# A change to a kernel

A Trainium2 kernel in Tile. Each change is traced through the code before it is run; then its result is given, and at the end why.

## The inputs

From the reference program:

~~~python
D_MODEL = 1024
BATCH = 1
SEQ = 1024
DEPTH = 2
HEAD_DIM = 64
N_HEADS_TOTAL = D_MODEL // HEAD_DIM
N_MEM_HEADS = 4
N_MIX_HEADS = N_HEADS_TOTAL - N_MEM_HEADS
D_MIX = N_MIX_HEADS * HEAD_DIM
D_MEMQ = N_MEM_HEADS * HEAD_DIM
MEM_TOKENS = 256
D_FF = 2816
CONV_WIDTH = 3
ROPE_THETA = 10000.0
Q_BLOCK = 128
DILATED_BRANCHES = ((128, 1), (512, 4), (2048, 16))
N_MIXERS = 2
N_A_LAYERS = (DEPTH + 1) // 2
N_B_LAYERS = DEPTH // 2
FOX_IN = 3 * D_MIX + N_MIX_HEADS + D_MEMQ
DIL_IN = 3 * D_MIX + D_MEMQ
NORM_EPS = 1e-6
NEG = -1e30
kernel_name = 'hybrid_fox_dilated_memory_convffn'
_drawn_inputs = setup_inputs
def setup_inputs(seed: int = 0) -> dict:
    key = jax.random.key(seed)
    ks = jax.random.split(key, 16)
    f32 = jnp.float32
    nrm = lambda k, shape, scale: jax.random.normal(k, shape, f32) * scale
    forget_bias_init = 3.0
    return {
        'x': nrm(ks[0], (BATCH, SEQ, D_MODEL), 1.0),
        'mem': nrm(ks[1], (BATCH, MEM_TOKENS, D_MODEL), 1.0),
        'norm_mix': 1.0 + nrm(ks[2], (DEPTH, D_MODEL), 0.1),
        'norm_mem': 1.0 + nrm(ks[3], (DEPTH, D_MODEL), 0.1),
        'norm_ffn': 1.0 + nrm(ks[4], (DEPTH, D_MODEL), 0.1),
        'w_in_fox': nrm(ks[5], (N_A_LAYERS, D_MODEL, FOX_IN), D_MODEL ** -0.5),
        'b_forget': forget_bias_init + nrm(ks[6], (N_A_LAYERS, N_MIX_HEADS), 0.5),
        'w_in_dil': nrm(ks[7], (N_B_LAYERS, D_MODEL, DIL_IN), D_MODEL ** -0.5),
        'w_mem_kv': nrm(ks[8], (DEPTH, D_MODEL, 2 * D_MEMQ), D_MODEL ** -0.5),
        'w_out': nrm(ks[9], (DEPTH, D_MODEL, D_MODEL), D_MODEL ** -0.5),
        'w_up': nrm(ks[10], (DEPTH, D_MODEL, 2 * D_FF), D_MODEL ** -0.5),
        'conv_w': nrm(ks[11], (DEPTH, CONV_WIDTH, 2 * D_FF), CONV_WIDTH ** -0.5),
        'conv_b': nrm(ks[12], (DEPTH, 2 * D_FF), 0.02),
        'w_down': nrm(ks[13], (DEPTH, D_FF, D_MODEL), D_FF ** -0.5),
        'norm_final': 1.0 + nrm(ks[14], (D_MODEL,), 0.1),
    }
def setup_inputs(seed=0):
    import zlib
    import numpy as np
    out = dict(_drawn_inputs(seed))
    spreads = {}
    factors = {'norm_mem': 4.923, 'conv_b': 2.773}
    for name, (base, spread) in spreads.items():
        noise = np.random.default_rng([zlib.crc32(name.encode()), seed]).standard_normal(out[name].shape)
        drawn = base * np.exp(spread * noise) if base else spread * noise
        out[name] = __import__('jax').numpy.asarray(drawn.astype(out[name].dtype))
    for name, factor in factors.items():
        out[name] = (out[name] * factor).astype(out[name].dtype)
    return out
~~~

## The kernel

This version passes the check below. Parts that the changes do not touch are left out, as marked.

~~~python
import itertools
import concourse.bass as bass
from concourse import mybir
from concourse._compat import with_exitstack
F32 = mybir.dt.float32
R32 = mybir.dt.float32r
BF16 = mybir.dt.bfloat16
AF = mybir.ActivationFunctionType
ALU = mybir.AluOpType
AX = mybir.AxisListType
P = 128
T = 1024
KD = 8
NT = T // P
HT = 512
MT = 256
NMIX = 12
NPAIR = NMIX // 2
FFC = 22
GROUPS = [4, 4, 4, 4, 2, 4]
EPS = 1e-6
WC = 512
BIG = 3.0e38
@with_exitstack
def trunk(ctx, tc, a, out):
    nc = tc.nc
    sb = ctx.enter_context(tc.tile_pool(name="sb", bufs=1))
    pp = ctx.enter_context(tc.tile_pool(name="ps", bufs=1, space=bass.MemoryType.PSUM))
    dram = ctx.enter_context(tc.tile_pool(name="dram", bufs=1, space=bass.MemoryType.DRAM))
    def big(name, dt=R32):
        return sb.tile([P, 8, 2 * P], dt, tag="v", name=name, bufs=3)
    def qk(name, dt=R32):
        return sb.tile([P, T], dt, tag="qk", name=name, bufs=10)
    def ptt(name, shape, dt=R32):
        return sb.tile(shape, dt, tag="pt", name=name, bufs=6)
    def yt(name):
        return sb.tile([P, T], F32, tag="P", name=name, bufs=3)
    def tab(name):
        return sb.tile([P, T], F32, tag="tab", name=name, bufs=3)
    def sqt(name, dt=F32):
        return sb.tile([P, HT], dt, tag="sq", name=name, bufs=5)
    def small(name, w=4, tag="m", bufs=8):
        return sb.tile([P, w], F32, tag=tag, name=name, bufs=bufs)
    PS = pp.tile([P, 8, HT], F32, name="PS")
    BANKS = {"s": (0, 1, 2), "tp": (3, 4), "p": (5, 6), "o": (7,)}
    rot = {}
    busy = set()
    def bank_of(key, ids):
        while True:
            rot[key] = rot.get(key, -1) + 1
            b = ids[rot[key] % len(ids)]
            if b not in busy:
                rot["last"] = b
                return PS[:, b, :]
    def bank(tag):
        return bank_of(tag, BANKS[tag])
    def psp():
        return bank("p")
    ident = sb.tile([P, P], F32, name="ident")
    ones = sb.tile([P, P], F32, name="ones")
    identb = sb.tile([P, P], BF16, name="identb")
    trim = sb.tile([P, P], BF16, name="trim")
    gains = sb.tile([P, 7, KD], F32, name="gains")
    mhalf = sb.tile([P, 4], F32, name="mhalf")
    nc.vector.memset(ones, 1.0)
    nc.vector.memset(mhalf, -0.5)
    warm = small("warm")
    nc.scalar.activation(warm, mhalf, AF.Square)
    nc.scalar.dma_start(gains, a["gains"])
    nc.scalar.dma_start(ident, a["c_ident"])
    nc.scalar.dma_start(identb, a["c_identb"])
    nc.scalar.dma_start(trim, a["c_trim"])
    o_scr = [[dram.tile([P, T], F32, name=f"oscr{l}_{c}") for c in range(KD)] for l in range(2)]
    h_scr = [[dram.tile([P, HT], F32, name=f"hscr{c}_{h}") for h in range(2)] for c in range(KD)]
    hf_scr = [[[dram.tile([P, HT], F32, name=f"hfscr{l}_{c}_{h}") for h in range(2)] for c in range(KD)]
              for l in range(2)]
    g_scr = [[dram.tile([P, T], F32, name=f"gscr{l}_{j}") for j in range(FFC)] for l in range(2)]
    c_scr = dram.tile([NMIX, T], F32, name="cscr")
    def move(dst, src):
        nc.sync.dma_start(dst.bitcast(F32) if dst.dtype == R32 else dst,
                          src.bitcast(F32) if src.dtype == R32 else src)
    def load_w(src, cols=1024, home=None):
        hi = home("whi", [P, 1024]) if home else sb.tile([P, 1024], R32, tag="whi", name="whi", bufs=3)
        lo = home("wlo", [P, 1024]) if home else sb.tile([P, 1024], R32, tag="wlo", name="wlo", bufs=3)
        if isinstance(src, list):
            ends = list(itertools.accumulate(x.shape[-1] for x in src))
            parts = [(x, slice(e - x.shape[-1], e)) for x, e in zip(src, ends)]
        else:
            if len(src.shape) == 3:
                src = src.rearrange("p k n -> p (k n)")
            ws = [slice(c0, min(cols, c0 + WC)) for c0 in range(0, cols, WC)]
            parts = [(src[:, w], w) for w in ws]
        for part, w in parts:
            n = w.stop - w.start
            raw = sb.tile([P, WC], F32, tag="wraw", name="wraw", bufs=4)
            nc.sync.dma_start(raw[:, :n], part)
            nc.scalar.copy(hi[:, w], raw[:, :n])
            nc.gpsimd.tensor_tensor(lo[:, w], raw[:, :n], hi[:, w].bitcast(F32), op=ALU.subtract)
        return hi, lo
    def x_tiles(half):
        return (sb.tile([P, KD, HT], R32, tag=f"xh{half}", name=f"xh{half}"),
                sb.tile([P, KD, HT], R32, tag=f"xl{half}", name=f"xl{half}"))
    def norm_rb(acc, psum, n=4):
        return list(norm_stages(acc, psum, n))[-1]
    def norm_stages(acc, psum, n=4):
        st = psum()
        for t in range(n):
            nc.tensor.matmul(st[:, t:t + 1], lhsT=acc[:, t * P:(t + 1) * P], rhs=ones[:, 0:1], start=True, stop=True)
        ms = small("nms")
        nc.vector.tensor_scalar(ms[:, :n], st[:, :n], 1.0 / T, EPS, op0=ALU.mult, op1=ALU.add)
        rs = small("nrs")
        nc.gpsimd.tensor_tensor(rs[:, :n], ms[:, :n], mhalf[:, :n], op=ALU.pow)
        dg = sqt("dg").rearrange("p (n q) -> p n q", n=4)
        nc.vector.tensor_tensor(dg[:, :n, :], ident.unsqueeze(1).to_broadcast([P, n, P]),
                                rs[:, :n].unsqueeze(2).to_broadcast([P, n, P]), op=ALU.mult)
        yield None
        rb = psum()
        nc.tensor.matmul(rb[:, :n * P], lhsT=ones, rhs=dg[:, :n, :], start=True, stop=True)
        yield rb
    def square_acc(acc, h, first, sq=None):
        w = h.shape[-1]
        if first:
            nc.scalar.activation(acc[:, :w], h, AF.Square)
            return
        sq = (sq or sqt)("sq")
        nc.scalar.activation(sq[:, :w], h, AF.Square)
        nc.vector.tensor_tensor(acc[:, :w], acc[:, :w], sq[:, :w], op=ALU.add)
    def norm_split(h_k, rb, gi, hi, lo):
        for k in range(KD):
            w = h_k(k).shape[-1]
            xn = sqt("xn")
            nc.vector.scalar_tensor_tensor(xn[:, :w], h_k(k), gains[:, gi, k:k + 1], rb[:, :w],
                                           op0=ALU.mult, op1=ALU.mult)
            nc.scalar.copy(hi(k), xn[:, :w])
            eng = nc.gpsimd if k % 2 else nc.vector
            eng.tensor_tensor(lo(k), xn[:, :w], hi(k).bitcast(F32), op=ALU.subtract)
    def mm3g(ps, whi, wlo, xhi, xlo, nk, cost=0, first=True, last=True):
        b = rot.get("last")
        busy.add(b)
        for k in range(nk):
            nc.tensor.matmul(ps, lhsT=whi(k), rhs=xhi(k), start=(first and k == 0), stop=False)
            nc.tensor.matmul(ps, lhsT=whi(k), rhs=xlo(k), start=False, stop=False)
            nc.tensor.matmul(ps, lhsT=wlo(k), rhs=xhi(k), start=False, stop=(last and k == nk - 1))
            yield 3 * cost
        busy.discard(b)
    def run(g):
        for _ in g:
            pass
    def mm3(*args):
        run(mm3g(*args))
    def cols(w, n=P):
        return lambda k: w[:, k * n:(k + 1) * n]
    def put_v(dst, ps):
        s = ps.rearrange("p (h d) -> p h d", h=2)
        f = dst.rearrange("p h (s d) -> p (h s) d", s=2)
        dh = f[:, 0::3, :]
        nc.scalar.copy(dh, s)
        nc.vector.tensor_tensor(f[:, 1:3, :], s, dh.bitcast(F32), op=ALU.subtract)
    def mem_norm(l):
        four = lambda t: t.rearrange("p (k t) -> p k t", k=4)
        mh = [four(qk(f"mh{i}") if l == 0 else ptt(f"mh{i}", [P, T])) for i in range(2)]
        ml = [four(sb.tile([P, T], R32, tag="tab", name=f"ml{i}", bufs=3)) for i in range(2)]
        macc = sqt("macc")
        def rows(k):
            t = sqt("mT").rearrange("p (k t) -> p k t", k=2)
            nc.sync.dma_start(t, a["memT"][:, k:k + 2, :])
            return t
        for k in range(0, KD, 2):
            t = rows(k)
            for x in range(2):
                square_acc(macc, t[:, x, :], k + x == 0)
        yield
        for rb in norm_stages(macc, psp, 2):
            yield
        mhk, mlk = (lambda k: mh[k // 4][:, k % 4, :]), (lambda k: ml[k // 4][:, k % 4, :])
        for k in range(0, KD, 2):
            t = rows(k)
            for x in range(2):
                nc.vector.scalar_tensor_tensor(t[:, x, :], t[:, x, :], gains[:, 3 * l + 1, k + x:k + x + 1], rb[:, :MT],
                                               op0=ALU.mult, op1=ALU.mult)
            hi, lo = (m[k // 4][:, k % 4:k % 4 + 2, :] for m in (mh, ml))
            nc.scalar.copy(hi, t)
            (nc.gpsimd if k % 4 else nc.vector).tensor_tensor(lo, t, hi.bitcast(F32), op=ALU.subtract)
        MEM[l] = mhk, mlk
    def mem_kv(l, mhk, mlk, kms, vm):
        for c in range(2):
            hi, lo = load_w(a["wkm"][l, c])
            ps = psp()
            mm3(ps[:, :MT], cols(hi), cols(lo), mhk, mlk, KD)
            t = sqt("kmn", R32).rearrange("p (x t) -> p x t", x=2)
            nc.scalar.copy(t[:, 0, :], ps[:, :MT])
            nc.vector.tensor_tensor(t[:, 1, :], ps[:, :MT], t[:, 0, :].bitcast(F32), op=ALU.subtract)
            for half in range(2):
                src = t[half * 64:half * 64 + 64, :, :]
                move(kms[c][0:64, :, half, :], src)
                move(kms[c][64:128, :, half, :], src)
            yield
        ps = [bank("s") for _ in range(2)]
        for i in range(2):
            hi, lo = load_w(a["wvm"][l, i])
            for t in range(2):
                ts_ = slice(t * P, (t + 1) * P)
                mm3(ps[t][:, :256], lambda k: mhk(4 * i + k)[:, ts_], lambda k: mlk(4 * i + k)[:, ts_],
                    cols(hi, 256), cols(lo, 256), 4, 0, i == 0, i == 1)
            yield
        for t in range(2):
            for pr in range(2):
                put_v(vm[:, t, 2 * pr:2 * pr + 2, :], ps[t][:, pr * P:(pr + 1) * P])
    X = [None, None]
    MEM = {}
    NEXT = []
    O = {}
    H = {}
    HC = {}
    PART = {}
    KORD = list(range(NPAIR - 2)) + [NPAIR, NPAIR + 1, NPAIR - 2, NPAIR - 1]
    def h_tiles(half):
        if half == 0:
            t = [big("h0", F32).rearrange("p a b -> p (a b)").rearrange("p (n t) -> p n t", n=4) for _ in range(2)]
            H[0] = lambda n: t[n // 4][:, n % 4, :]
            HC[0] = lambda c: t[c // 2][:, 2 * (c % 2):2 * (c % 2) + 2, :]
        else:
            t = big("h1", F32).rearrange("p a b -> p (a b)").rearrange("p (n t) -> p n t", n=4)
            u = [yt("h1").rearrange("p (n t) -> p n t", n=2) for _ in range(2)]
            H[1] = lambda n: t[:, n, :] if n < 4 else u[n // 2 - 2][:, n % 2, :]
            HC[1] = lambda c: t[:, 2 * c:2 * c + 2, :] if c < 2 else u[c - 2]
    def load_h(l, n, half, dst=None):
        nc.sync.dma_start((dst or H[half])(n), a["xT"][:, n, half * HT:half * HT + HT] if l == 0 else h_scr[n][half])
    def load_o(l, half):
        if (l, half) in O:
            return O[l, half]
        oh, ol = O[l, half] = x_tiles(half)
        for c in KORD[:-1]:
            raw = sqt("oraw")
            nc.sync.dma_start(raw, o_scr[l][c][:, half * HT:half * HT + HT])
            nc.scalar.copy(oh[:, c, :], raw)
            nc.gpsimd.tensor_tensor(ol[:, c, :], raw, oh[:, c, :].bitcast(F32), op=ALU.subtract)
        return oh, ol
    def residual(ps, n, half, src=None):
        nc.vector.tensor_tensor(H[half](n), (src or H[half])(n), ps, op=ALU.add)
    def x_split(half, rb, gi):
        X[half] = x_tiles(half)
        xh, xl = X[half]
        norm_split(H[half], rb, gi, lambda k: xh[:, k, :], lambda k: xl[:, k, :])
    def out_rest(l, half, acc, psum, order):
        oh, ol = O[l, half]
        late = None
        whole = [n for kind, n in order if kind == "c"]
        ws = {whole[0]: load_w(a["wo"][l, whole[0]])}
        wl = load_w(a["wol"][l])
        yield
        for i, (kind, n) in enumerate(order):
            if kind == "f":
                hi, lo, ks = *wl, [(NPAIR - 1, n)]
            else:
                m = whole.index(n) + 1
# ... lines 257 to 272 left out
    TS = {}
    def t_tile(i):
        if i < 4:
            t = sb.tile([P, 2, 4, HT], R32, tag=("xh0", "xl0", "xh1", "xl1")[i], name=f"t{i}")
            TS[i] = lambda x, c: t[:, x, 2 * c:2 * c + 2, :]
        else:
            us = []
            for u in range(4):
                tag, n = (("qk", 10), (("whi", "wlo")[u % 2], 3), (("whi", "wlo", "tab", "tab")[u], 3))[i - 4]
                us.append(sb.tile([P, T], R32, tag=tag, name=f"t{i}", bufs=n).rearrange("p (k t) -> p k t", k=2))
            TS[i] = lambda x, c: us[2 * x + c]
        return TS[i]
    def t_k(i, x):
        return lambda k: TS[i](x, k // 2)[:, k % 2, :]
    def quarter(r, h, c):
        return HC[h](2 * r + c)
    SUM = {}
    def t_sum(i, c, a0, a1, op, dst=None):
        SUM[i, c] = yt("tsum").rearrange("p (k t) -> p k t", k=2) if dst is None else dst
        nc.vector.tensor_tensor(SUM[i, c], a0, a1, op=op)
    def t_cast(i, c):
        t = TS[i] if i in TS else t_tile(i)
        nc.scalar.copy(t(0, c), SUM[i, c])
    def t_rest(i, c):
        nc.vector.tensor_tensor(TS[i](1, c), SUM[i, c], TS[i](0, c).bitcast(F32), op=ALU.subtract)
    def norm_in_place(l, half, rb, order):
        for k in order:
            nc.vector.scalar_tensor_tensor(H[half](k), H[half](k), gains[:, 3 * l + 2, k:k + 1], rb,
                                           op0=ALU.mult, op1=ALU.mult)
    RB = {}
    def up_x0(l):
        TS.clear()
        for c in range(2):
            norm_in_place(l, 0, RB[l], (2 * c, 2 * c + 1))
            SUM[0, c] = quarter(0, 0, c)
            t_cast(0, c)
        yield
        for c in range(2):
            t_rest(0, c)
            yield
        norm_in_place(l, 0, RB[l], (4, 5))
        for c in range(2):
            t_sum(1, c, quarter(1, 0, c), quarter(0, 0, c), ALU.subtract)
            t_cast(1, c)
            if c == 0:
                norm_in_place(l, 0, RB[l], (6, 7))
            yield
            t_rest(1, c)
            yield
    def attention_phase(l):
        with tc.manual_schedule(engines={mybir.EngineType.PE}):
            if l == 0:
                z = small("z", NT * NMIX, "z", 1).rearrange("p (t h) -> p t h", t=NT)
                bfb = small("bfb", NMIX, "bfb", 1)
                nc.scalar.dma_start(bfb, a["bf"])
            vts = {}
            def proj_v(g):
                wf = (l == 0 and g == 0)
                n = 268 if wf else 256
                kb = 3 if wf else 4
                hl, tiles = [], []
                def half_of(half):
                    if half == 0:
                        if wf:
                            hl.extend(load_w(a["wvf"][:, 3 * i:min(3 * i + 3, KD), :], cols=n * min(3, KD - 3 * i))
                                      for i in range(3))
                        else:
                            hl.extend(load_w(a[f"wv{l}"][g, i]) for i in range(2))
                        tiles.extend(big("vt").rearrange("p t (h d) -> p t h d", h=2) for _ in range(2))
                        vts[2 * g], vts[2 * g + 1] = tiles
                    xh, xl = X[half]
                    for tt in range(4):
                        t = 4 * half + tt
                        ts_ = slice(tt * P, tt * P + P)
                        ps = psp()
                        yield from mm3g(ps[:, :n], lambda k: xh[:, k, ts_], lambda k: xl[:, k, ts_],
                                        lambda k: hl[k // kb][0][:, (k % kb) * n:(k % kb) * n + n],
                                        lambda k: hl[k // kb][1][:, (k % kb) * n:(k % kb) * n + n], KD, 113)
                        if wf:
                            nc.vector.tensor_tensor(z[:, t, :], ps[:, 256:268], bfb, op=ALU.add)
                        for pr in range(2):
                            put_v(tiles[pr][:, t, :, :], ps[:, pr * P:(pr + 1) * P])
                return half_of(0), half_of(1)
            def proj_fm(hl, half, rope):
                hi, lo = hl
                hs = slice(half * HT, half * HT + HT)
                xh, xl = X[half]
                ps = psp()
                yield from mm3g(ps, cols(hi), cols(lo), lambda k: xh[:, k, :], lambda k: xl[:, k, :], KD, 216)
                if not rope:
                    return ps, nc.vector
                q, qr, qs = sqt("ropeq"), sqt("roper"), sqt("ropeqs")
                nc.scalar.copy(qr, ps)
                nc.vector.tensor_tensor(q, ps, ropec[:, hs], op=ALU.mult)
                for b in range(4):
                    nc.sync.dma_start(qs[32 * b:32 * b + 32, :], qr[32 * (b ^ 1):32 * (b ^ 1) + 32, :])
                nc.gpsimd.tensor_tensor(qs, qs, ropes[:, hs], op=ALU.mult)
                nc.vector.tensor_tensor(q, q, qs, op=ALU.add)
                return q, nc.gpsimd
            def proj_q(wi, half, dst, rope):
                if half == 0:
                    dst["w" + str(wi)] = load_w(a[f"wq{l}"][wi])
                    dst["q"] = qk("qa"), qk("qb")
                src, eng = yield from proj_fm(dst["w" + str(wi)], half, rope)
                hs = slice(half * HT, half * HT + HT)
                for i, t in enumerate(dst["q"]):
                    r, o = slice(64 * i, 64 * i + 64), slice(64 - 64 * i, 128 - 64 * i)
                    nc.scalar.copy(t[r, hs], src[r, :])
                    eng.tensor_tensor(t[o, hs], src[r, :], t[r, hs].bitcast(F32), op=ALU.subtract)
            def proj_k(wi, half, dst, rope):
                if half == 0:
                    dst["w" + str(wi)] = load_w(a[f"wq{l}"][wi])
                    dst["k"], dst["kl"] = (qk("ka"), qk("kb")), (qk("kla"), qk("klb"))
                src, eng = yield from proj_fm(dst["w" + str(wi)], half, rope)
                hs = slice(half * HT, half * HT + HT)
                for i, (t, u) in enumerate(zip(dst["k"], dst["kl"])):
                    r, o = slice(64 * i, 64 * i + 64), slice(64 - 64 * i, 128 - 64 * i)
                    nc.scalar.copy(t[r, hs], src[r, :])
                    move(t[o, hs], t[r, hs])
                    eng.tensor_tensor(u[r, hs], src[r, :], t[r, hs].bitcast(F32), op=ALU.subtract)
                    move(u[o, hs], u[r, hs])
            ops = {p: {} for p in range(NPAIR)}
            def pair_q(p, half):
                return proj_q(2 + 2 * p, half, ops[p], l == 1)
            def pair_k(p, half):
                return proj_k(3 + 2 * p, half, ops[p], l == 1)
            def scores(y, m, qst, kst, klt, i, nk, bias, tri):
                qs = slice(i * P, (i + 1) * P)
                npc = (nk + HT - 1) // HT
                for pc in range(npc):
                    c0, c1 = pc * HT, min(nk, pc * HT + HT)
                    s = bank("s")
                    mask = tri and pc == npc - 1
                    sw = s[:, :c1 - c0]
                    nc.tensor.matmul(sw, lhsT=qst[:, qs], rhs=kst[:, c0:c1], start=True, stop=False)
                    nc.tensor.matmul(sw, lhsT=qst[:, qs], rhs=klt[:, c0:c1], start=False, stop=not mask)
                    if mask:
                        nc.tensor.matmul(s[:, c1 - c0 - P:c1 - c0], lhsT=identb, rhs=trim, start=False, stop=True)
# ... lines 411 to 418 left out
            def transpose_p(y, j0, nj, ph, pl):
                tp = bank("tp").rearrange("p (j q) -> p j q", j=4)
                for jj in range(nj):
                    j = j0 + jj
                    nc.tensor.transpose(tp[:, jj, :], y[:, j * P:(j + 1) * P], ident)
                nc.scalar.copy(ph, tp[:, :nj, :])
                nc.vector.tensor_tensor(pl, tp[:, :nj, :], ph.bitcast(F32), op=ALU.subtract)
            def fold(o, odd, c, half):
                rows = slice(64, 128) if odd else slice(0, 64)
                other = slice(0, 64) if odd else slice(64, 128)
                t = sqt("fold")
                nc.scalar.copy(t[rows, :], o[other, :])
                nc.vector.tensor_tensor(t[rows, :], o[rows, :], t[rows, :], op=ALU.add)
                if c == NPAIR - 1:
                    oh, ol = load_o(l, half)
                    nc.scalar.copy(oh[rows, c, :], t[rows, :])
                    nc.vector.tensor_tensor(ol[rows, c, :], t[rows, :], oh[rows, c, :].bitcast(F32), op=ALU.subtract)
                    return
                nc.sync.dma_start(o_scr[l][c][rows, half * HT:half * HT + HT], t[rows, :])
            def new_m():
                return small("m")
            def mem_attn(qms, kms, vm, fill):
                ys, pts = {}, {}
                seq = [(c, hh, i) for c in range(2) for hh in range(2) for i in range(NT // 2)]
                D = 1
                for s in range(len(seq) + D + 1):
# ... lines 445 to 486 left out
                    fill.go(.3)
            def out_part(half, rows):
                oh, ol = load_o(l, half)
                if half == 0:
# ... lines 491 to 503 left out
            def out_last():
                acc = sqt("acc")
                order = [("c", 6)] + [("f", n) for n in range(6)] + [("c", 7)]
                yield from out_rest(l, 0, acc, lambda: bank_of("fin", (0, 1, 2)), order)
                for rb in norm_stages(acc, psp):
                    if rb is not None:
                        RB[l] = rb
                    yield
            def forget():
# ... lines 513 to 530 left out
                for half in range(2):
                    ps = psp()
                    nt = 4 * half + 4
                    for t in range(nt):
                        c0 = max(t * P - half * HT, 0)
                        g0 = half * HT + c0 - t * P
                        nc.tensor.matmul(ps[:NMIX, c0:HT], lhsT=lf[:, t * NMIX:(t + 1) * NMIX],
                                         rhs=cu[:, g0:g0 + HT - c0], start=(t == 0), stop=(t == nt - 1))
                    nc.scalar.copy(crow[:NMIX, half * HT:half * HT + HT], ps[:NMIX, :])
                nc.sync.dma_start(c_scr, crow[:NMIX, :])
            class Fill:
                def __init__(self):
                    self.q, self.now, self.credit, self.rate = [], 0, 0.0, 0.0
                def add(self, gen, cst, dl, early=-1000, name=None):
                    self.q.append([gen, cst, dl, early, name])
                def at(self, now):
                    self.now, cum, self.rate = now, 0.0, 0.0
                    for it in self.q:
                        if it[3] > now:
                            break
                        cum += it[1]
                        self.rate = max(self.rate, cum / max(it[2] - now, 0.5))
                    self.credit = min(self.credit, 0.0)
                def go(self, frac):
                    self.credit += self.rate * frac
                    while self.credit > 0 and self.q and self.q[0][3] <= self.now:
                        self.step()
                def step(self):
                    cst = next(self.q[0][0], None)
                    if cst is None:
                        self.q.pop(0)
                    else:
                        self.credit -= cst
                        self.q[0][1] -= cst
                def need(self, name):
                    while any(it[4] == name for it in self.q):
                        self.step()
                def drain(self):
                    while self.q:
                        self.step()
            def x_load(half):
                hs = slice(half * HT, half * HT + HT)
                xs = []
                for k in range(0, KD, 2):
                    t = yt("xT") if half and k < 4 else ptt("xT", [P, T], F32)
                    t = t.rearrange("p (k t) -> p k t", k=2)
                    xs.append(t)
                    for kk in range(2):
                        nc.sync.dma_start(t[:, kk, :], a["xT"][:, k + kk, hs])
                return xs
            def x_norm(half, xs):
                acc = sqt("xacc")
                for k in range(KD):
                    square_acc(acc, xs[k // 2][:, k % 2, :], k == 0,
                               lambda name: sb.tile([P, HT], F32, tag="v", name=name, bufs=3))
                yield
                for rb in norm_stages(acc, psp):
                    yield
                X[half] = x_tiles(half)
                xh, xl = X[half]
                norm_split(lambda k: xs[k // 2][:, k % 2, :], rb, 0, lambda k: xh[:, k, :], lambda k: xl[:, k, :])
            none = iter(())
            xn = [none, none]
            if l == 0:
                run(mem_norm(0))
                xn[0] = x_norm(0, x_load(0))
                next(xn[0])
            vk = big("vk").rearrange("p a b -> p (a b)")
            km = yt("km").bitcast(R32)
            kms = [k.rearrange("p (x h t) -> p x h t", x=2, h=2) for k in (vk[:, T:], km)]
            vm = vk[:, :T].rearrange("p (t h d) -> p t h d", t=2, h=4)
            nx = NEXT[0] if l else none
            for i, _ in enumerate(mem_kv(l, *MEM[l], kms, vm)):
                if i:
                    next(xn[0], None)
                next(nx, None)
            run(nx)
            qmd = [{}, {}]
            for half in range(2):
                if l == 0 and half == 0:
                    xn[1] = x_norm(1, x_load(1))
                    next(xn[1])
                for c in range(2):
                    run(proj_q(c, half, qmd[c], False))
                    next(xn[1], None)
                run(xn[1])
            qms = [d["q"] for d in qmd]
            if l == 1:
                ropec, ropes, toep = tab("ropec"), tab("ropes"), tab("toep")
                nc.sync.dma_start(ropec, a["c_ropec"])
                nc.sync.dma_start(ropes, a["c_ropes"])
                nc.sync.dma_start(toep, a["c_toep"])
            fill = Fill()
            QK, V, OP = 24 * 216, 96 * 113, 21 * 216
            v0 = proj_v(0)
# ... lines 626 to 635 left out
            else:
# ... lines 637 to 640 left out
                fill.add(v0[1], V, 6, name=("vb", 0))
            mem_attn(qms, kms, vm, fill)
            while len(fill.q) > l:
                fill.step()
# ... lines 645 to 656 left out
            fill.add(out_part(1, 4), 4 * OP, 98, 84, "o1")
            seq = [(p, hh, i) for p in range(NPAIR) for hh in range(2) for i in range(NT)]
            st = {}
            D = 2
            def emit_s(s):
# ... lines 662 to 675 left out
            def emit_t(s):
                p, hh, i = seq[s]
                y = st.pop(("y", s))
                iw = slice((i % 2) * P, (i % 2 + 1) * P)
                for jb in range(i // 4 + 1):
                    key = ("pt", s // 2, jb)
                    if key not in st:
                        st[key] = (ptt("pth", [P, 4, MT]), ptt("ptl", [P, 4, MT]))
                    ph, pl = st[key]
                    nj = min(4, i + 1 - 4 * jb)
                    transpose_p(y, 4 * jb, nj, ph[:, :nj, iw], pl[:, :nj, iw])
# ... lines 687 to 702 left out
            LAST = len(seq) - 5 + D + 1
# ... lines 704 to 740 left out
    def qk_set(name, shape):
        return qk(name)
    def ffn_phase(l):
        with tc.manual_schedule(engines={mybir.EngineType.PE}):
            ffn(l)
    def ffn(l):
        ALL = (5, 6, 7, 0, 3, 1, 4, 2)
        TURN = (4, 5, 6, 7, 0, 1, 2, 3)
        cw = small("cw", 2 * FFC * 4, "cw", 1).rearrange("p (c j) -> p c j", j=4)
        nc.sync.dma_start(cw, a["cw"][:, l])
        V, G = nc.vector, nc.gpsimd
        A, R = {}, {}
        sets = itertools.cycle([ptt] * 3 + [qk_set] * 3)
        two = lambda t: t.rearrange("p (q n) -> p q n", q=2)
        def w_set():
            home = next(sets)
            return two(home("ahi", [P, 1024])), two(home("alo", [P, 1024]))
        def w_raw(j):
            if j < 2:
                r0, r1 = two(tab("araw")), two(tab("araw"))
            else:
                r = big("araw", F32).rearrange("p a b -> p (a b)").rearrange("p (q n) -> p q n", q=4)
                r0, r1 = r[:, 0:2, :], r[:, 2:4, :]
            for t, m, r in ((r0[:, 0, :], 1, 1), (r1[:, 0, :], 1, 0), (r0[:, 1, :], 0, 0), (r1[:, 1, :], 0, 1)):
                nc.sync.dma_start(t, a["wu"][l, 2 * j + m, :, r * WC:r * WC + WC])
            R[j] = r0, r1
            A[j] = {}
        def w_split(j, part, eng):
            src, (hi, lo), ms = R[j, part]
            nc.scalar.copy(hi, src)
            eng.tensor_tensor(lo, src, hi.bitcast(F32), op=ALU.subtract)
        def w_alpha(j):
            r0, r1 = R[j]
            s = two(yt("asum") if j == 1 else tab("asum"))
            V.tensor_tensor(s, r0, r1, op=ALU.add)
            h, lo = w_set()
            A[j][2], A[j][5] = ((h[:, i, :], lo[:, i, :]) for i in range(2))
            return s, h, lo
        def w_beta(j):
            h, lo = w_set()
            A[j][4], A[j][3] = ((h[:, i, :], lo[:, i, :]) for i in range(2))
            return R[j][0], h, lo
        def w_delta(j):
            r0, r1 = R[j]
            for i in range(2):
                V.tensor_tensor(r1[:, i, :], r1[:, i, :], r0[:, 1 - i, :], op=ALU.subtract)
            h, lo = w_set()
            A[j][6], A[j][7] = ((h[:, i, :], lo[:, i, :]) for i in range(2))
            return r1, h, lo
        def w_gamma(j):
            r0, _ = R[j]
            V.tensor_tensor(r0[:, 1, :], r0[:, 1, :], r0[:, 0, :], op=ALU.add)
            h, lo = (sb.tile([P, WC], R32, tag="wraw", name="adia", bufs=4) for _ in range(2))
            A[j][1] = h, lo
            return r0[:, 1, :], h, lo
        def cast(o):
            nc.scalar.copy(o[1], o[0])
        def rest(o, eng):
            eng.tensor_tensor(o[2], o[0], o[1].bitcast(F32), op=ALU.subtract)
        def prep(j, fs, eng):
            for f in fs:
                o = f(j)
                cast(o)
                rest(o, eng)
        XI = {2: 0, 4: 1, 3: 2, 5: 3, 1: 4, 6: 5, 7: 6}
        S = {}
        def product(j, m, b):
            w, x = A[j][m], XI[m]
            mm3(PS[:, b, :], cols(w[0]), cols(w[1]), t_k(x, 0), t_k(x, 1), 4)
            S[j, m] = PS[:, b, :]
        def s_copy(j, m):
            S[j, "s", m] = sqt("s")
            nc.scalar.copy(S[j, "s", m], S[j, m])
        def s_diff(j):
            S[j, "d"] = sqt("d")
            G.tensor_tensor(S[j, "d"], S[j, "s", 3], S[j, "s", 2], op=ALU.subtract)
        def s_e(j):
            V.tensor_tensor(S[j, "d"], S[j, 1], S[j, "d"], op=ALU.add)
        def u21(j):
            V.tensor_tensor(S[j, 4], S[j, 4], S[j, "s", 2], op=ALU.add)
        def u12(j):
            V.tensor_tensor(S[j, 5], S[j, 5], S[j, "s", 3], op=ALU.add)
        def u22(j):
            V.tensor_tensor(S[j, 6], S[j, 6], S[j, "d"], op=ALU.add)
        def g_1(j):
            V.tensor_tensor(S[j, "s", 2], S[j, 4], S[j, "d"], op=ALU.add)
        def g_2(j):
            V.tensor_tensor(S[j, "s", 2], S[j, "s", 2], S[j, 5], op=ALU.subtract)
        def u11(j):
            V.tensor_tensor(S[j, 7], S[j, 7], S[j, "s", 2], op=ALU.add)
        CV = {}
        def conv_a(j, s, b):
            u = PS[:, b + 2 - 2 * s:b + 4 - 2 * s, :].rearrange("p a t -> p (a t)")
            w = lambda i: cw[:, 2 * j + s, i:i + 1]
            t = yt("cv")
            CV[j, s] = t, u, w
            nc.scalar.activation(t, u, AF.Identity, bias=w(3), scale=w(2))
        def conv_d(j, s, d):
            t, u, w = CV[j, s]
            V.scalar_tensor_tensor(t[:, d:], u[:, :T - d], w(2 - d), t[:, d:], op0=ALU.mult, op1=ALU.add)
        def silu(j):
            t = CV[j, 1][0]
            nc.scalar.activation(t, t, AF.Silu)
        def gated(j):
            v, g = CV[j, 0][0], CV[j, 1][0]
            G.tensor_tensor(v, v, g, op=ALU.mult)
            nc.sync.dma_start(g_scr[l][j], v)
        def whole(j, b):
            conv_a(j, 1, b)
            conv_d(j, 1, 1)
            conv_d(j, 1, 2)
            silu(j)
            conv_a(j, 0, b)
            conv_d(j, 0, 1)
            conv_d(j, 0, 2)
            gated(j)
        def s_less(j):
            S[j, "d"] = S[j, "s", 2]
            G.tensor_tensor(S[j, "d"], S[j, "s", 3], S[j, "s", 2], op=ALU.subtract)
        def g_0(j):
            S[j, "s", 2] = S[j, "s", 3]
        acc = sqt("acc")
# ... lines 863 to 1070 left out
        def g_split(k, half, t):
            raw = sqt("graw")
            nc.sync.dma_start(raw, g_scr[l][k][:, half * HT:half * HT + HT])
            nc.scalar.copy(t[:, 0, :], raw)
            nc.vector.tensor_tensor(t[:, 1, :], raw, t[:, 0, :].bitcast(F32), op=ALU.subtract)
            return t
        g1 = []
        def g1_tile(k):
            if k < 8:
                if k % 4 == 0:
                    g1.append(sb.tile([P, 4, 2, HT], R32, tag=("xh1", "xl1")[k // 4], name="g1"))
                return g1[k // 4][:, k % 4, :, :]
            two = lambda t: t.rearrange("p (x t) -> p x t", x=2)
            if k < 18:
                return two(qk("g1"))
            return two(sb.tile([P, T], R32, tag=("whi", "wlo")[k % 2], name="g1", bufs=3))
# ... lines 1087 to 1089 left out
        for gi, G in enumerate(GROUPS):
            b0, nb = base[gi], 8 // G
            gt = sb.tile([P, 4, 2, HT], R32, tag=("xh0", "xl0")[gi % 2], name="g0")
            for k in range(G):
                g_split(b0 + k, 0, gt[:, k, :, :])
            for b in range(G):
                hi, lo = load_w(a["wd"][l, b0 + b], home=ptt)
                for i in range(nb * G):
                    n, k = b * nb + i // G, i % G
                    w = slice(i * P, i * P + P)
                    first, end = (gi == 0 and k == 0), (gi == len(GROUPS) - 1 and k == G - 1)
                    nc.tensor.matmul(bks[n], lhsT=hi[:, w], rhs=gt[:, k, 0, :], start=first, stop=False)
                    nc.tensor.matmul(bks[n], lhsT=hi[:, w], rhs=gt[:, k, 1, :], start=False, stop=False)
                    nc.tensor.matmul(bks[n], lhsT=lo[:, w], rhs=gt[:, k, 0, :], start=False, stop=end)
            for k in range(G):
                G1.append(g_split(b0 + k, 1, g1_tile(b0 + k)))
            if gi == 4:
                h_tiles(0)
                for n in range(KD):
                    nc.sync.dma_start(H[0](n), hf_scr[l][n][0])
        def finish(n, half, ps, acc):
            residual(ps, n, half)
            square_acc(acc, H[half](n), n == 0)
            if l == 0:
                nc.sync.dma_start(h_scr[n][half], H[half](n))
        def after(half, acc):
            for rb in norm_stages(acc, psp if half else lambda: bank_of("after", (2, 3))):
                yield
            if l == 0:
                x_split(half, rb, 3)
                return
            for k in range(KD):
                nc.vector.scalar_tensor_tensor(H[half](k), H[half](k), gains[:, 6, k:k + 1], rb, op0=ALU.mult, op1=ALU.mult)
                nc.sync.dma_start(out[:, k, half * HT:half * HT + HT], H[half](k))
        acc = sqt("acc")
        for n in range(KD):
            finish(n, 0, bks[n], acc)
        nx = after(0, acc)
        acc = sqt("acc")
        mn = mem_norm(1) if l == 0 else iter(())
        rot["turn"] = -1
        for n in range(KD):
            ps = bank_of("turn", TURN)
            open_ = rot["last"]
            busy.add(open_)
            for b in range(0, len(GROUPS), 2):
                src = []
                for gi in (b, b + 1):
                    G = GROUPS[gi]
                    o = (n % (8 // G)) * G * P
                    src.append(a["wd"][l, base[gi] + n // (8 // G), :, o:o + G * P])
                hi, lo = load_w(src, home=ptt)
                for k in range(GROUPS[b] + GROUPS[b + 1]):
                    e = base[b] + k
                    w, g = slice(k * P, k * P + P), G1[e]
                    nc.tensor.matmul(ps, lhsT=hi[:, w], rhs=g[:, 0, :], start=(e == 0), stop=False)
                    nc.tensor.matmul(ps, lhsT=hi[:, w], rhs=g[:, 1, :], start=False, stop=False)
                    nc.tensor.matmul(ps, lhsT=lo[:, w], rhs=g[:, 0, :], start=False, stop=(e == FFC - 1))
                if (n, b) in ((0, 4), (1, 0), (1, 2)):
                    next(nx, None)
                if (n, b) in ((2, 4), (4, 2), (5, 0), (5, 2)):
                    next(mn, None)
                if (n, b) == (0, 0):
                    h_tiles(1)
                    for i in range(KD):
                        nc.sync.dma_start(H[1](i), hf_scr[l][i][1])
            busy.discard(open_)
            finish(n, 1, ps, acc)
        nx = after(1, acc)
        if l == 0:
            NEXT.append(nx)
        else:
            run(nx)
    for l in range(2):
        attention_phase(l)
        ffn_phase(l)
def _layouts(i):
# ... lines 1167 to 1170 left out
    def fm(w, n):
        return w.reshape(KD, P, n, P).transpose(2, 1, 0, 3).reshape(n, P, KD * P)
    def nat(w):
        n = w.shape[1]
        return w.reshape(2, 4, P, n).transpose(0, 2, 1, 3).reshape(2, P, 4 * n)
    r = {}
    r["xT"] = c(f["x"][0].T.reshape(KD, P, T).transpose(1, 0, 2))
    r["memT"] = c(f["mem"][0].T.reshape(KD, P, MT).transpose(1, 0, 2))
    for l, w in ((0, f["w_in_fox"][0]), (1, f["w_in_dil"][0])):
        q, k, v, qm = w[:, 0:768], w[:, 768:1536], w[:, 1536:2304], w[:, -256:]
# ... lines 1181 to 1187 left out
    kv = f["w_mem_kv"]
    r["wkm"] = c(np.stack([fm(kv[l][:, :256], 2) for l in range(2)], 0))
    r["wvm"] = c(np.stack([nat(kv[l][:, 256:]) for l in range(2)], 0))
    r["wo"] = c(np.stack([fm(f["w_out"][l], 8) for l in range(2)], 0))
# ... lines 1192 to 1226 left out
def kernel(**inputs):
# ... lines 1228 to 1233 left out
    for name, v in _layouts(inputs).items():
        arrays[f"in_{name}"] = v
        args[name] = nc.dram_tensor(f"in_{name}", v.shape, mybir.dt.from_np(v.dtype), kind="ExternalInput").ap()
    out = nc.dram_tensor("out_0", (P, KD, T), F32, kind="ExternalOutput").ap()
# ... lines 1238 to 1243 left out
~~~

## The check

Each version is built for the chip and then run in the instruction-level simulator with its race detector on. The run must end, and the outputs must be finite and agree with the reference within bounds. A version can fail by a data race, a semaphore race, a deadlock, NaN or inf, wrong values, a read of memory that it has not written, or a refusal by the build. The simulator fills memory that was never written with NaN and refuses most reads of bytes that still belong to an earlier tile. Tile gives a tile its slot at its first write; tiles of one tag take their slots in the order in which the code first writes them, while other ready work may be reordered; a deadlock over slots is found when the kernel is built.

## Change 1, to the kernel above

~~~diff
--- before.py
+++ after.py
@@ -100,15 +100,13 @@
     def x_tiles(half):
         return (sb.tile([P, KD, HT], R32, tag=f"xh{half}", name=f"xh{half}"),
                 sb.tile([P, KD, HT], R32, tag=f"xl{half}", name=f"xl{half}"))
-    def norm_rb(acc, psum, n=4):
-        return list(norm_stages(acc, psum, n))[-1]
-    def norm_stages(acc, psum, n=4):
+    def norm_stages(acc, psum, n=4, keep=None):
         st = psum()
         for t in range(n):
             nc.tensor.matmul(st[:, t:t + 1], lhsT=acc[:, t * P:(t + 1) * P], rhs=ones[:, 0:1], start=True, stop=True)
         ms = small("nms")
         nc.vector.tensor_scalar(ms[:, :n], st[:, :n], 1.0 / T, EPS, op0=ALU.mult, op1=ALU.add)
-        rs = small("nrs")
+        rs = keep if keep is not None else small("nrs")
         nc.gpsimd.tensor_tensor(rs[:, :n], ms[:, :n], mhalf[:, :n], op=ALU.pow)
         dg = sqt("dg").rearrange("p (n q) -> p n q", n=4)
         nc.vector.tensor_tensor(dg[:, :n, :], ident.unsqueeze(1).to_broadcast([P, n, P]),
@@ -150,51 +148,59 @@
         run(mm3g(*args))
     def cols(w, n=P):
         return lambda k: w[:, k * n:(k + 1) * n]
-    def put_v(dst, ps):
+    def put_v(dst, ps, scale=None):
         s = ps.rearrange("p (h d) -> p h d", h=2)
         f = dst.rearrange("p h (s d) -> p (h s) d", s=2)
         dh = f[:, 0::3, :]
-        nc.scalar.copy(dh, s)
-        nc.vector.tensor_tensor(f[:, 1:3, :], s, dh.bitcast(F32), op=ALU.subtract)
-    def mem_norm(l):
+        if scale is None:
+            nc.scalar.copy(dh, s)
+            nc.vector.tensor_tensor(f[:, 1:3, :], s, dh.bitcast(F32), op=ALU.subtract)
+        else:
+            nc.scalar.activation(dh, s, AF.Copy, scale=scale)
+            nc.vector.scalar_tensor_tensor(f[:, 1:3, :], s, scale, dh.bitcast(F32), op0=ALU.mult, op1=ALU.subtract)
+    def gain_split(h, g, hi, lo, eng):
+        nc.scalar.activation(hi, h, AF.Copy, scale=g)
+        eng.scalar_tensor_tensor(lo, h, g, hi.bitcast(F32), op0=ALU.mult, op1=ALU.subtract)
+    rbm = sb.tile([P, MT], F32, name="rbm")
+    rsm = small("rsm", 2, "rsm", 1)
+    def mem_rows():
+        ts = []
+        for k in range(0, KD, 2):
+            t = sqt("mT").rearrange("p (k t) -> p k t", k=2)
+            nc.sync.dma_start(t, a["memT"][:, k:k + 2, :])
+            ts.append(t)
+        return ts
+    def mem_split(l, ts):
         four = lambda t: t.rearrange("p (k t) -> p k t", k=4)
         mh = [four(qk(f"mh{i}") if l == 0 else ptt(f"mh{i}", [P, T])) for i in range(2)]
         ml = [four(sb.tile([P, T], R32, tag="tab", name=f"ml{i}", bufs=3)) for i in range(2)]
-        macc = sqt("macc")
-        def rows(k):
-            t = sqt("mT").rearrange("p (k t) -> p k t", k=2)
-            nc.sync.dma_start(t, a["memT"][:, k:k + 2, :])
-            return t
-        for k in range(0, KD, 2):
-            t = rows(k)
-            for x in range(2):
-                square_acc(macc, t[:, x, :], k + x == 0)
-        yield
-        for rb in norm_stages(macc, psp, 2):
+        mhk, mlk = (lambda k: mh[k // 4][:, k % 4, :]), (lambda k: ml[k // 4][:, k % 4, :])
+        for k in range(KD):
+            gain_split(ts[k // 2][:, k % 2, :], gains[:, 3 * l + 1, k:k + 1], mhk(k), mlk(k), nc.vector)
+        MEM[l] = mhk, mlk
+    def mem_stats(ts):
+        macc = sb.tile([P, HT], F32, tag="v", name="macc", bufs=3)
+        for k in range(KD):
+            square_acc(macc[:, :MT], ts[k // 2][:, k % 2, :], k == 0,
+                       lambda name: sb.tile([P, HT], F32, tag="v", name=name, bufs=3))
+        for rb in norm_stages(macc, psp, 2, rsm):
             yield
-        mhk, mlk = (lambda k: mh[k // 4][:, k % 4, :]), (lambda k: ml[k // 4][:, k % 4, :])
-        for k in range(0, KD, 2):
-            t = rows(k)
-            for x in range(2):
-                nc.vector.scalar_tensor_tensor(t[:, x, :], t[:, x, :], gains[:, 3 * l + 1, k + x:k + x + 1], rb[:, :MT],
-                                               op0=ALU.mult, op1=ALU.mult)
-            hi, lo = (m[k // 4][:, k % 4:k % 4 + 2, :] for m in (mh, ml))
-            nc.scalar.copy(hi, t)
-            (nc.gpsimd if k % 4 else nc.vector).tensor_tensor(lo, t, hi.bitcast(F32), op=ALU.subtract)
-        MEM[l] = mhk, mlk
-    def mem_kv(l, mhk, mlk, kms, vm):
+        nc.scalar.copy(rbm, rb[:, :MT])
+    def mem_kv(l, mhk, mlk, kms, vm, wk=None):
         for c in range(2):
-            hi, lo = load_w(a["wkm"][l, c])
+            hi, lo = wk[c] if wk else load_w(a["wkm"][l, c])
             ps = psp()
             mm3(ps[:, :MT], cols(hi), cols(lo), mhk, mlk, KD)
+            yield
+            f = sqt("kmf")[:, :MT]
             t = sqt("kmn", R32).rearrange("p (x t) -> p x t", x=2)
-            nc.scalar.copy(t[:, 0, :], ps[:, :MT])
-            nc.vector.tensor_tensor(t[:, 1, :], ps[:, :MT], t[:, 0, :].bitcast(F32), op=ALU.subtract)
+            nc.vector.tensor_tensor(f, ps[:, :MT], rbm, op=ALU.mult)
+            nc.scalar.copy(t[:, 0, :], f)
+            nc.vector.tensor_tensor(t[:, 1, :], f, t[:, 0, :].bitcast(F32), op=ALU.subtract)
             for half in range(2):
                 src = t[half * 64:half * 64 + 64, :, :]
                 move(kms[c][0:64, :, half, :], src)
                 move(kms[c][64:128, :, half, :], src)
-            yield
         ps = [bank("s") for _ in range(2)]
         for i in range(2):
             hi, lo = load_w(a["wvm"][l, i])
@@ -205,7 +211,7 @@
             yield
         for t in range(2):
             for pr in range(2):
-                put_v(vm[:, t, 2 * pr:2 * pr + 2, :], ps[t][:, pr * P:(pr + 1) * P])
+                put_v(vm[:, t, 2 * pr:2 * pr + 2, :], ps[t][:, pr * P:(pr + 1) * P], rsm[:, t:t + 1])
     X = [None, None]
     MEM = {}
     NEXT = []
@@ -323,6 +329,8 @@
         with tc.manual_schedule(engines={mybir.EngineType.PE}):
             if l == 0:
                 z = small("z", NT * NMIX, "z", 1).rearrange("p (t h) -> p t h", t=NT)
+                rsx = small("rsx", NT, "rsx", 1)
+                rbx = tab("rbx")
                 bfb = small("bfb", NMIX, "bfb", 1)
                 nc.scalar.dma_start(bfb, a["bf"])
             vts = {}
@@ -349,9 +357,10 @@
                                         lambda k: hl[k // kb][0][:, (k % kb) * n:(k % kb) * n + n],
                                         lambda k: hl[k // kb][1][:, (k % kb) * n:(k % kb) * n + n], KD, 113)
                         if wf:
-                            nc.vector.tensor_tensor(z[:, t, :], ps[:, 256:268], bfb, op=ALU.add)
+                            nc.vector.scalar_tensor_tensor(z[:, t, :], ps[:, 256:268], rsx[:, t:t + 1], bfb,
+                                                           op0=ALU.mult, op1=ALU.add)
                         for pr in range(2):
-                            put_v(tiles[pr][:, t, :, :], ps[:, pr * P:(pr + 1) * P])
+                            put_v(tiles[pr][:, t, :, :], ps[:, pr * P:(pr + 1) * P], None if l else rsx[:, t:t + 1])
                 return half_of(0), half_of(1)
             def proj_fm(hl, half, rope):
                 hi, lo = hl
@@ -359,6 +368,10 @@
                 xh, xl = X[half]
                 ps = psp()
                 yield from mm3g(ps, cols(hi), cols(lo), lambda k: xh[:, k, :], lambda k: xl[:, k, :], KD, 216)
+                if l == 0:
+                    q = sqt("qs")
+                    nc.vector.tensor_tensor(q, ps, rbx[:, hs], op=ALU.mult)
+                    return q, nc.gpsimd
                 if not rope:
                     return ps, nc.vector
                 q, qr, qs = sqt("ropeq"), sqt("roper"), sqt("ropeqs")
@@ -578,42 +591,59 @@
                     for kk in range(2):
                         nc.sync.dma_start(t[:, kk, :], a["xT"][:, k + kk, hs])
                 return xs
-            def x_norm(half, xs):
-                acc = sqt("xacc")
+            def x_gain(half, xs):
+                X[half] = x_tiles(half)
+                xh, xl = X[half]
+                for k in range(KD):
+                    gain_split(xs[k // 2][:, k % 2, :], gains[:, 0, k:k + 1], xh[:, k, :], xl[:, k, :], nc.vector)
+            def x_stats(half, xs):
+                acc = sb.tile([P, HT], F32, tag="v", name="xacc", bufs=3)
                 for k in range(KD):
                     square_acc(acc, xs[k // 2][:, k % 2, :], k == 0,
                                lambda name: sb.tile([P, HT], F32, tag="v", name=name, bufs=3))
-                yield
-                for rb in norm_stages(acc, psp):
+                for rb in norm_stages(acc, psp, 4, rsx[:, 4 * half:4 * half + 4]):
                     yield
-                X[half] = x_tiles(half)
-                xh, xl = X[half]
-                norm_split(lambda k: xs[k // 2][:, k % 2, :], rb, 0, lambda k: xh[:, k, :], lambda k: xl[:, k, :])
+                nc.scalar.copy(rbx[:, half * HT:half * HT + HT], rb)
             none = iter(())
-            xn = [none, none]
+            st, wk = [none, none], None
             if l == 0:
-                run(mem_norm(0))
-                xn[0] = x_norm(0, x_load(0))
-                next(xn[0])
+                mt = mem_rows()
+                wk = [load_w(a["wkm"][l, c]) for c in range(2)]
+                xs = [x_load(0), None]
+                mem_split(0, mt)
+                ms = mem_stats(mt)
+                next(ms)
             vk = big("vk").rearrange("p a b -> p (a b)")
             km = yt("km").bitcast(R32)
             kms = [k.rearrange("p (x h t) -> p x h t", x=2, h=2) for k in (vk[:, T:], km)]
             vm = vk[:, :T].rearrange("p (t h d) -> p t h d", t=2, h=4)
             nx = NEXT[0] if l else none
-            for i, _ in enumerate(mem_kv(l, *MEM[l], kms, vm)):
-                if i:
-                    next(xn[0], None)
+            for i, _ in enumerate(mem_kv(l, *MEM[l], kms, vm, wk)):
+                if l == 0:
+                    if i == 0:
+                        run(ms)
+                        x_gain(0, xs[0])
+                    elif i == 1:
+                        st[0] = x_stats(0, xs[0])
+                        next(st[0])
+                    elif i == 2:
+                        xs[1] = x_load(1)
                 next(nx, None)
             run(nx)
             qmd = [{}, {}]
             for half in range(2):
-                if l == 0 and half == 0:
-                    xn[1] = x_norm(1, x_load(1))
-                    next(xn[1])
                 for c in range(2):
-                    run(proj_q(c, half, qmd[c], False))
-                    next(xn[1], None)
-                run(xn[1])
+                    g = proj_q(c, half, qmd[c], False)
+                    if l == 0 and half == 0 and c == 0:
+                        for _ in range(KD):
+                            next(g)
+                        run(st[0])
+                        x_gain(1, xs[1])
+                        st[1] = x_stats(1, xs[1])
+                    run(g)
+                    if half == 0:
+                        next(st[1], None)
+                run(st[1])
             qms = [d["q"] for d in qmd]
             if l == 1:
                 ropec, ropes, toep = tab("ropec"), tab("ropes"), tab("toep")
@@ -1126,7 +1156,7 @@
             finish(n, 0, bks[n], acc)
         nx = after(0, acc)
         acc = sqt("acc")
-        mn = mem_norm(1) if l == 0 else iter(())
+        mt = []
         rot["turn"] = -1
         for n in range(KD):
             ps = bank_of("turn", TURN)
@@ -1147,8 +1177,10 @@
                     nc.tensor.matmul(ps, lhsT=lo[:, w], rhs=g[:, 0, :], start=False, stop=(e == FFC - 1))
                 if (n, b) in ((0, 4), (1, 0), (1, 2)):
                     next(nx, None)
-                if (n, b) in ((2, 4), (4, 2), (5, 0), (5, 2)):
-                    next(mn, None)
+                if l == 0 and (n, b) == (2, 4):
+                    mt = mem_rows()
+                if l == 0 and (n, b) == (5, 0):
+                    mem_split(1, mt)
                 if (n, b) == (0, 0):
                     h_tiles(1)
                     for i in range(KD):
~~~

### Trace

1. The diff, hunk by hunk.
- `norm_stages` gains `keep`; `norm_rb` goes.
- `put_v` gains `scale`; `gain_split` is new; `rbm` [128,256] and `rsm` [128,2] are new SBUF tiles.
- `mem_norm` becomes `mem_rows` (four `sq` tiles), `mem_split` (`qk`/`pt`, `tab`) and `mem_stats` (`v`, banks 5/6).
- `mem_kv` takes `wk`, multiplies keys by `rbm` through a `sq` tile, and scales values by `rsm`.
- In layer 0, `rsx` [128,8] and `rbx` (a `tab` slot) are added; `z`, `put_v` and `proj_fm` apply them.
- `x_norm` becomes `x_gain` and `x_stats`; the driver is reordered.
- `ffn` calls `mem_rows` at (2,4) and `mem_split(1, mt)` at (5,0).

2. Is the algebra kept? The factor per token commutes with the contraction over features. `st[:, t]` puts token t·128+p on partition p, so `rs[p,t]` is the token-major factor and `rb[p, t·128+q]` is its row-major broadcast. Keys and queries have tokens on the free axis and use `rbm`/`rbx[:, hs]`; values and `z` have tokens on partitions and use `rsm[:, t:t+1]`/`rsx[:, t:t+1]`. `rsx[:, 4 * half:4 * half + 4]` matches `t = 4 * half + tt`. In `z` the bias is added after the multiply. For layer 1 the memory statistics do not depend on the gain, so reusing `rbm` and `rsm` is exact; the gain is `gains[:, 4, k]`. Layer 1's x still passes `x_split`, and `put_v` gets `None`. The values agree.

3. Operands. `gain_split` is ACT with a [P,1] scale from SBUF, then DVE `scalar_tensor_tensor` with two SBUF tensors starting at partition 0. `put_v` has one PSUM tensor, one SBUF tensor and an SBUF scalar, within the limit of one PSUM tensor input that the Trainium skill's PSUM page gives for VectorE. `lo` subtracts the rounded `hi` from the fresh product, so the split keeps its remainder. In `proj_fm`, layer 0 now returns SBUF `q` with `nc.gpsimd`; GpSimd no longer would meet PSUM, because `src` is `sqt("qs")`. The half-partition-shifted subtract has the operand form that the rope branch also gives GpSimd. Legal.

4. `rbm` before its first read. `next(ms)` issues the statistics matmuls, `rsm` and `dg`. `mem_kv` c=0 runs its products and yields; at i=0 `run(ms)` issues `rb` and `nc.scalar.copy(rbm, rb[:, :MT])`. Only then does `nc.vector.tensor_tensor(f, ps[:, :MT], rbm, ...)` follow. Banks: `st` 5, `ps` 6, `rb` 5; `ps` survives. c=1 takes 6 after the read of f, then `x_stats(0)` takes 5 at i=1. Safe.

5. `rbx` before its first read. `proj_q` c=0 half 0 is stepped `KD`=8 times. `mm3g` has exactly eight yields, so the generator rests inside it, with its bank still in `busy`. `run(st[0])` asks `psp()` for `rb` and `bank_of` returns bank 5, which is not busy. The copy into `rbx` half 0 is issued, then `run(g)` discards the bank and reads `rbx`. `st[1]` is advanced once after c=0 and once after c=1, and `run(st[1])` writes half 1 before the loop reaches half 1. `x_gain(1)` sets `X[1]` in time as well. For layer 1, `st` holds exhausted iterators and `next(st[1], None)` is harmless. `st` is later rebound to a dict after all these uses.

6. Slots in layer 0.
- `sq` has five: four `mT` plus `dg`. `macc` and its squares are in `v`, so `mT` tiles are released by `mem_split` and `mem_stats` alone. `dg` of `x_stats(0)` then stands beside `kmf` and `kmn`: three.
- `v` has three: `macc` and squares are released before `vk` is first written (the moves of c=0); then `vk`, `xacc`, one square.
- `pt` has six: four for x half 0, two for half 1.
- `P` has three: `km` first written by c=1's moves, then two `xT` at i=2.
- `whi`/`wlo` have three: two from `wk`, then the value weights.
- `tab` has three: `ml0`, `ml1`, `rbx`. `rbx` lives until the last pair projection of layer 0. Whether `forget` or `emit_s` takes tabs is in left-out lines and is not judged.

7. Slots in `ffn`, layer 0. At (2,4), is `sq` full? `acc` of half 1 is live from n=0, and four `mT` make five. `finish(2, 1)` then wants a square tile, and so do `finish(3)` and `finish(4)`, while `mT` is released only by `mem_split` at (5,0), later in the code. Is that a cycle? The square waits for `mT[0]`, released by `gain_split` k=0 and 1. Those write `mh0` and `ml0`: `mh0` is a `pt` tile behind the weights up to (5,0), whose slots are freed by PE matmuls of n=3 to 5.

8. Do these matmuls need `finish(2)`? With `rot["turn"] = -1`, n=0..7 take banks 4,5,6,7,0,1,2,3, each once. So n=3, 4, 5 write 7, 0, 1 and wait for no residual of half 1. Their weights need `wraw`, ACT, GpSimd and `pt`, none of which needs the square. The residual of n=2 and its store to `h_scr` also precede the square and need no `sq` slot. Only PE is held to code order; ACT and DVE may run ready work such as `load_w` copies and `gain_split` ahead of the square. The three squares wait in tag order and then get slots from `mT`. `after(1)`'s `dg` comes later. No cycle closes.

9. Earlier `sq` work there: `x_split(0, ...)` runs at (1,2) and its `xn` tiles precede `mT`; their writes depend on bank 2/3 results already issued. `mh0`, `mh1` leave four `pt` slots, two loads in flight, for the remainder. That suffices because each load is consumed before the next group's matmuls end.

10. Space, in bytes per partition. `v` 24576, `qk` 40960, `pt` 24576, `P` 12288, `tab` 12288, `sq` 10240, `whi`+`wlo` 24576, `wraw` 8192, x tiles 65536: 223232. Constants and small tiles printed (`ident`, `ones`, `identb`, `trim`, `gains`, `mhalf`, `m`, `z`, `bfb`, `cw`) add about 3200, making 226432. New: `rbm` 1024, `rsm` 32, `rsx` 32, so 227520 against 229376. At most 1856 bytes remain, before any scratch carveout and any tiles with own tags in left-out lines. The passing total already exceeds 208 KiB, so the full 16 KiB scratch carveout does not bind. No overflow is shown.

11. Removed names: `norm_rb`, `mem_norm` and `x_norm` have no remaining printed caller. Cross-engine waits come from Tile's tracking of each named tile, so the moved reads of `rsx`, `rbx`, `rsm` and `rbm` get theirs.

12. Weighing: the riskiest new access is the four `mT` tiles filling `sq` beside `acc` from (2,4) to (5,0); it is closed by `TURN` giving every n its own bank and by only PE being held in order. Unseen tab use and the thin space margin remain as doubts. The forecast is a pass.

Verdict before the run: it passes the check (chance of passing: 77 in 100).

### Result

The version passed the check.

## Why change 1 passed

A near version read memory that it had not written, or went out of bounds:

~~~text
RuntimeError: Attempt to read data for sbuf tensor rbx_193 (id: 17) accessed memory that's uninitialized
~~~

From that version to this one:

~~~diff
--- before.py
+++ after.py
@@ -157,8 +157,8 @@
             nc.vector.tensor_tensor(f[:, 1:3, :], s, dh.bitcast(F32), op=ALU.subtract)
         else:
-            nc.scalar.activation(dh, s, AF.Identity, scale=scale)
+            nc.scalar.activation(dh, s, AF.Copy, scale=scale)
             nc.vector.scalar_tensor_tensor(f[:, 1:3, :], s, scale, dh.bitcast(F32), op0=ALU.mult, op1=ALU.subtract)
     def gain_split(h, g, hi, lo, eng):
-        nc.scalar.activation(hi, h, AF.Identity, scale=g)
+        nc.scalar.activation(hi, h, AF.Copy, scale=g)
         eng.scalar_tensor_tensor(lo, h, g, hi.bitcast(F32), op0=ALU.mult, op1=ALU.subtract)
     rbm = sb.tile([P, MT], F32, name="rbm")
@@ -596,6 +596,5 @@
                 xh, xl = X[half]
                 for k in range(KD):
-                    gain_split(xs[k // 2][:, k % 2, :], gains[:, 0, k:k + 1], xh[:, k, :], xl[:, k, :],
-                               nc.vector)
+                    gain_split(xs[k // 2][:, k % 2, :], gains[:, 0, k:k + 1], xh[:, k, :], xl[:, k, :], nc.vector)
             def x_stats(half, xs):
                 acc = sb.tile([P, HT], F32, tag="v", name="xacc", bufs=3)
@@ -643,5 +642,7 @@
                         st[1] = x_stats(1, xs[1])
                     run(g)
-                    next(st[1], None)
+                    if half == 0:
+                        next(st[1], None)
+                run(st[1])
             qms = [d["q"] for d in qmd]
             if l == 1:
~~~

The weakest place is the second half of `rbx`. `norm_stages` yields twice, so `x_stats` stops twice. Only the third resume reaches `nc.scalar.copy(rbx[:, half * HT:half * HT + HT], rb)`.

In the near version `st[1]` was resumed once after each `run(g)` by `next(st[1], None)`. Half 0 gave two resumes, c=0 and c=1, which ended at the two yields. The third came after c=0 of half 1, whose `run(g)` had already issued `nc.vector.tensor_tensor(q, ps, rbx[:, hs], op=ALU.mult)` for columns 512 to 1023. The message names `rbx_193` as uninitialized; it names no instruction, but this line of `proj_fm` is the only one in the change that reads `rbx`.

In the passing version `run(st[1])` stands after the c loop, so at the end of half 0 it finishes the generator and issues the copy. Half 0 of `rbx` is covered by `run(st[0])`, called while `proj_q` rests at its eighth `mm3g` yield, before its multiply.

The rule comes from the code: the copy must be issued before the read, since Tile builds dependencies from the traced order and cannot make a read wait for a write traced after it. The message confirms the unwritten read. The near version was not run on a chip.

The trace in hindsight. The forecast was right. Step 5 decided it: it advances `st[1]` once per c and has `run(st[1])` write half 1 before half 1 begins, the very order the near version lacked.

Step 3 is false in "GpSimd no longer would meet PSUM": the earlier branch was `return ps, nc.vector`, so GpSimd never met it there. Step 8 is false in that the store to `h_scr` precedes the square: `finish` calls `square_acc` before `nc.sync.dma_start(h_scr[n][half], H[half](n))`. The store depends on the residual and needs no `sq` slot, so the conclusion of step 8 stands.

The counts recheck: eight `mm3g` yields, 223232 and 227520 bytes, at most 1856 left.

The doubts in steps 6 and 10, over tabs and tags in left-out lines, rested on unseen code; the pass settles that neither stops this build. It likewise confirms that the `sq` wait of steps 7 to 9 closes no cycle.

To carry over. When a generator with several yields fills a tile piecewise, count its resumes up to the line that writes, and check that this line is issued before the first read of each part of the tile.
